# A change to a kernel

A Trainium2 kernel in raw Bass. Each change is traced through the code before it is run; then its result is given, and at the end why.

## The inputs

From the reference program:

~~~python
D_MODEL = 1024
BATCH = 1
SEQ = 512
DEPTH = 2
N_META = 16
N_A_LAYERS = DEPTH // 2
N_B_LAYERS = DEPTH - N_A_LAYERS
NORM_EPS = 1e-6
GDN_QK_HEADS = 8
GDN_V_HEADS = 16
GDN_DK = 128
GDN_DV = 128
GDN_CONV = 4
GDN_CHUNK = 64
GDN_QK_W = GDN_QK_HEADS * GDN_DK
GDN_V_W = GDN_V_HEADS * GDN_DV
GDN_CONV_W = 2 * GDN_QK_W + GDN_V_W
GDN_IN_W = GDN_CONV_W + GDN_V_W + 2 * GDN_V_HEADS
MLA_HEADS = 16
MLA_NOPE = 128
MLA_ROPE = 64
MLA_V = 128
MLA_Q_RANK = 256
MLA_KV_RANK = 128
MLA_QK = MLA_NOPE + MLA_ROPE
MLA_V_W = MLA_HEADS * MLA_V
MLA_IN_W = MLA_Q_RANK + MLA_V_W
ROPE_THETA = 10000.0
Q_BLOCK = 128
DEPTH_2 = 1
CTX_LEN = 256
GRID_W = 64
EPS = 1e-6
MIX_WIDTH = D_MODEL
GLA_WIDTH = MIX_WIDTH // 2
DIFF_WIDTH = MIX_WIDTH - GLA_WIDTH
GLA_HEADS = 4
GLA_DV = GLA_WIDTH // GLA_HEADS
GLA_DK = GLA_DV // 2
GLA_QK = GLA_HEADS * GLA_DK
GLA_GATE_RANK = 16
GLA_GATE_NORM = 16.0
GLA_CHUNK = 64
DIFF_HEADS = 4
DIFF_DV = DIFF_WIDTH // DIFF_HEADS
DIFF_DH = DIFF_DV // 2
def setup_inputs(seed=0):
    out = dict(first_inputs(seed))
    for name, value in second_inputs(seed + 1).items():
        if name != "x":
            out[name + "_2"] = value
    return out
def setup_inputs(seed=0):
    import zlib
    import numpy as np
    out = dict(_drawn_inputs(seed))
    spreads = {}
    factors = {'post_norm': 2.68,
     'gdn_out_norm': 2.867,
     'kv_norm': 4.585,
     'kv_latent_norm': 3.91,
     'mla_q_latent_norm': 8.0,
     'ctx_2': 2.813,
     'b_mod_2': 7.285,
     'norm1_g_2': 8.0,
     'gla_gate_up_2': 3.482,
     'gla_gate_bias_2': 8.0,
     'gla_norm_g_2': 8.0,
     'diff_q_norm_g_2': 8.0,
     'diff_k_norm_g_2': 8.0,
     'diff_lambda_q_2': 64.0,
     'diff_lambda_k_2': 8.0,
     'diff_norm_g_2': 64.0,
     'norm2_g_2': 8.0}
    for name, (base, spread) in spreads.items():
        noise = np.random.default_rng([zlib.crc32(name.encode()), seed]).standard_normal(out[name].shape)
        drawn = base * np.exp(spread * noise) if base else spread * noise
        out[name] = __import__('jax').numpy.asarray(drawn.astype(out[name].dtype))
    for name, factor in factors.items():
        out[name] = (out[name] * factor).astype(out[name].dtype)
    return out
~~~

## The kernel

This version passes the check below. Parts that the changes do not touch are left out, as marked.

~~~python
from contextlib import ExitStack
import concourse.bass as bass
import numpy as np
from concourse import mybir
F32 = mybir.dt.float32
ALU = mybir.AluOpType
ACT = mybir.ActivationFunctionType
AX = mybir.AxisListType
P = 128
D = 1024
KD = D // P
SEQ = 512
# ... lines 13 to 28 left out
CTX = 256
TOK2 = CTX + SEQ
FFN = 2816
KF = FFN // P
# ... lines 33 to 38 left out
    at, out = 0, {}
# ... lines 40 to 46 left out
def _tables():
    c = np.zeros((P, CONST_W), np.float32)
    def put(name, a):
        at, n = CONST[name]
# ... lines 51 to 66 left out
    perm = np.zeros((P, P), np.float32)
# ... lines 68 to 133 left out
class Chain:
    def __init__(self, eng, sem):
        self.eng, self.sem, self.base, self.n = eng, sem, 0, 0
    def link(self, ins):
        ins.then_inc(self.sem, 1)
        self.n += 1
        self.eng.wait_ge(self.sem, self.base + self.n)
# ... lines 141 to 144 left out
def two_blocks(nc, t):
    ctx = ExitStack()
    with ctx:
# ... lines 148 to 154 left out
        big = sb("big", KF * SEQ)
# ... lines 156 to 160 left out
        scr = sb("scr", SCR_N)
        PS = ctx.enter_context(nc.psum_tensor("PS", [P, 8, 512], F32))
        def const(name, rows=P):
            at, n = CONST[name]
            return CT[0:rows, at:at + n]
# ... lines 166 to 176 left out
        def col(name, k=0):
            at = VEC_ROWS[name][0] + k
            return COLS[:, at:at + 1]
# ... lines 180 to 182 left out
        eps = const("eps")[:, 0:1]
        eps128 = const("eps")[:, 1:2]
        one = const("eps")[:, 2:3]
        def halves(bank, rows=P):
            return PS[0:rows, bank:bank + 2, 0:HALF]
        def two(ap):
            return ap.rearrange("p (b n) -> p b n", b=2)
# ... lines 190 to 281 left out
        for k_, x_ in enumerate(SIDE):
# ... lines 283 to 314 left out
        def up(name, n):
            return s[name], n + REUSED.get(name, (None, 0))[1] + (name in CREDITED)
# ... lines 317 to 335 left out
        def gemm_out_pe(pe, n, src, banks, early=None, late=None):
            def rows(m, ks):
# ... lines 338 to 452 left out
        for h_ in range(1, MLA_HEADS):
# ... lines 454 to 498 left out
        def mla_pe(pe):
# ... lines 500 to 571 left out
            def score(n, q):
                j = n % 2
                if q == 0:
                    pe.wait_ge(*up("ex", order_no(n, 2)))
                elif n > 0:
                    pe.wait_ge(*up("ex", order_no(n - 1, 0 if q == 2 else q)))
                x = slice(q * P, (q + 1) * P)
                for a_, b_ in (((0, 272), (272, 528)) if q == 3 else ((0, KEYS[q]),)):
                    mm(scores(q)[:, a_:b_], qn_b[j][:, x], kn_b[j][:, a_:b_], start=True, stop=False)
                    ins = mm(scores(q)[:, a_:b_], qr_b[j][:, x], krr[:, a_:b_], start=False, stop=True)
                ins.then_inc(s["sc"], 1)
            def turn(n, q):
# ... lines 584 to 671 left out
            mm(PS[:, 4, 0:SEQ], const("mean_d"), gacc[:, 0:SEQ], start=True, stop=True).then_inc(s["mo_ms"], 1)
        def mla_act(act):
            A = nc.scalar.activation
            chain = Chain(act, s["act_chain2"])
            link = chain.link
            for k in range(KD):
                act.wait_ge(*up("gres", k + 1))
                A(sqm[:, k, :], hT[:, k, :], ACT.Square).then_inc(s["msq"], 1)
            act.wait_ge(*up("mms", 1))
            link(A(two(mrs), halves(6), ACT.Ln, bias=eps))
            A(mrs, mrs, ACT.Exp, scale=-0.5).then_inc(s["mrstd"], 1)
            act.wait_ge(*up("md_mm", 1))
            A(two(lat0), halves(0), ACT.Copy).then_inc(s["lat"], 1)
            A(two(latsq0), halves(0), ACT.Square).then_inc(s["latsq"], 1)
            for k in range(2):
                act.wait_ge(*up("md_mm", 3 + k))
                A(latq[:, k, :], PS[:, 4 + k, :], ACT.Copy).then_inc(s["lat"], 1)
                A(latsqq[:, k, :], PS[:, 4 + k, :], ACT.Square).then_inc(s["latsq"], 1)
            act.wait_ge(*up("krf", 1))
            A(two(krr), halves(2), ACT.Copy).then_inc(s["krr"], 1)
            act.wait_ge(*up("lms", 1))
            A(two(latr0), halves(0), ACT.Ln, bias=eps).then_inc(s["lrl"], 1)
            A(latrq, PS[:, 4, :], ACT.Ln, bias=eps).then_inc(s["lrl"], 1)
            act.wait_ge(*up("lrl", 1))
            A(latr0, latr0, ACT.Exp, scale=-0.5).then_inc(s["lrs"], 1)
            act.wait_ge(*up("lrl", 2))
            A(latrq, latrq, ACT.Exp, scale=-0.5).then_inc(s["lrs"], 1)
# ... lines 699 to 716 left out
            def soft(n, q):
                k = 4 * (n % 2) + q
                act.wait_ge(*up("mx", order_no(n, q)))
                if n > 0:
                    act.wait_ge(*up("tr", 4 * (n - 1) + (4, 3, 2, 3)[q]))
                A(pr_b[q], scores(q), ACT.Exp, bias=nms[:, k:k + 1], scale=MLA_SCALE, accum_out=psum_[:, k:k + 1])\
                    .then_inc(s["ex"], 1)
# ... lines 724 to 756 left out
            def context(m):
# ... lines 758 to 763 left out
                if m == 5:
                    A(sq2[:, :, 0:CTX], ctxT, ACT.Square).then_inc(s["sq2_d"], 1)
            gemm_out_act(act, "m", yq, lambda ap: ap[:, 0:SEQ], lambda b: PS[:, {0: MOUT[0], 2: MOUT[1], 4: 4}[b], :], context)
        def mla_dve(dve):
            V = nc.vector
            chain = Chain(dve, s["dve_chain2"])
            link = chain.link
# ... lines 771 to 779 left out
            V.tensor_tensor(two(krt), halves(2), two(rope), ALU.mult).then_inc(s["krt"], 1)
# ... lines 781 to 833 left out
        dq = scr[:, 3072:5120].rearrange("p (h n) -> p h n", h=4)
        dk = scr[:, 5120:8192].rearrange("p (h n) -> p h n", h=4)
        dv = scr[:, 8192:11264].rearrange("p (t n) -> p t n", t=6)
        T2 = scr[:, 11264:11264 + TAB2_W - MASK_W]
        acos, asin, starts = T2[:, 0:SEQ], T2[:, SEQ:2 * SEQ], T2[:, 2 * SEQ:2 * SEQ + TOK2]
        masks = CT[:, CONST["incl"][0]:CONST["incl"][0] + MASK_W]
        pmask = masks.rearrange("p (k n) -> p k n", n=32)
        mix = big[:, 0:4096].rearrange("p (k n) -> p k n", k=KD)
# ... lines 842 to 855 stand in the diff
        osq = scr[:, 17664:17664 + SEQ]
        keep = scr[:, 18176:18176 + SEQ]
        dst = scr[:, 19200:19400]
        SQ_MAX = 2.0 ** 64 * (1 - 2.0 ** -24)
        Y = scr[:, 8192:11264].rearrange("p (z k n) -> p z k n", z=2, k=2)
        Yt = big[:, 0:3072].rearrange("p (z k n) -> p z k n", z=2, k=2)
# ... lines 862 to 882 left out
        IN_SLOTS = [(1536, 32, "down"), (256, 256, "gk"), (0, 256, "gq"), (512, 256, "gv"), (768, 256, "gv"),
                    (1568, 256, "dq"), (1824, 256, "dq"), (2080, 256, "dk"), (2336, 256, "dk"), (2592, 256, "dv"),
                    (2848, 256, "dv"), (1024, 256, "gr"), (1280, 256, "gr")]
        IN_TILES = []
        seen = {}
        for n_, (_, w_, kind_) in enumerate(IN_SLOTS):
            for m_ in range(6 if kind_ in ("gv", "dv") else max(w_ // P, 1)):
                IN_TILES.append((n_, kind_, m_, seen.get(kind_, 0)))
                if kind_ not in ("gv", "dv"):
                    seen[kind_] = seen.get(kind_, 0) + 1
            if kind_ in ("gv", "dv"):
                seen[kind_] = seen.get(kind_, 0) + 1
        last_tile = [max(k for k, x in enumerate(IN_TILES) if x[0] == n_) for n_ in range(len(IN_SLOTS))]
# ... lines 896 to 942 stand in the diff
        for x_ in ORDER:
            PAIR_USES += {"lam": lambda x: [("lam", 0, "lam_d", 1)], "glog": lambda x: [("glog", x[1], "glog_e", x[1] + 1)],
                      "diag": lambda x: [("diag", 0, "gmask", 1)],
# ... lines 946 to 953 stand in the diff
                if LV[x_[1]][1] < 5:
                    masked_ += 1
                    PAIR_USES[k_] = x_ + ("gmask", masked_)
                else:
                    copied_ += 1
                    PAIR_USES[k_] = x_ + ("gcopy", copied_)
        PAIR_AT = {x_[0:2]: k_ for k_, x_ in enumerate(PAIR_USES)}
        def pair_bank(what, n):
            return 4 + 2 * (PAIR_AT[what, n] % 2)
# ... lines 963 to 965 left out
        def tile_bank(n):
            return 2 * (n % 2) if n < DV0 else 2 + n % 2
        def b2_sp(sp):
            sp.wait_ge(*up("mout", KD))
            sp.wait_ge(*up("mres", KD))
            def in_slot(n):
                at, w, _ = IN_SLOTS[n]
                sp.dma_start(wslot(n % 4, w), w2v[:, :, at:at + w]).then_inc(s["ii%d" % (n % 4)], 16)
# ... lines 974 to 981 stand in the diff
            sp.dma_start(T2, t["tables2"][:, MASK_W:TAB2_W]).then_inc(s["tab2_in"], 16)
            sp.dma_start(masks, t["tables2"][:, 0:MASK_W]).then_inc(s["tab2_in"], 16)
# ... lines 984 to 988 left out
            for n in range(2):
                sp.dma_start(wslot(n, 256), wo[:, :, 256 * n:256 * n + 256]).then_inc(s["wo_in%d" % n], 16)
            for n in range(2):
                sp.wait_ge(*up("wo_mm", 2 * n + 2))
                sp.dma_start(wslot(n, 256), wo[:, :, 256 * (n + 2):256 * (n + 3)]).then_inc(s["wo_in%d" % n], 16)
# ... lines 994 to 1024 left out
        def b2_pe(pe):
# ... lines 1026 to 1030 left out
            def tile(n, ka, kb):
                sl, kind, m, _ = IN_TILES[n]
                w = wslot(sl % 4, IN_SLOTS[sl][1])
                b = tile_bank(n)
                if ka == 0:
                    pe.wait_ge(*up("ii%d" % (sl % 4), 16 * (sl // 4 + 1)))
                    if n >= 2:
                        pe.wait_ge(*up("te", n - 1))
                    if n in MERGE_NEXT:
                        pe.wait_ge(*up("osr", MERGE_NEXT[n]))
                    if n == 21:
                        pe.wait_ge(*up("snap_d", 10))
                for k in range(ka, kb):
                    if n == 0:
                        pe.wait_ge(*up("xm_d", 2 * k + 2))
                    f = dict(start=(k == 0), stop=(k == KD - 1))
                    if kind in ("gv", "dv"):
                        ins = mm(PS[:, b, 0:256], xm[:, k, m * P:(m + 1) * P], w[:, k, :], **f)
# ... lines 1049 to 1057 stand in the diff
            def pair(what, n):
                last = pair_before(what, n)
                if last:
                    pe.wait_ge(*up(*last))
                return pair_bank(what, n)
            def lam():
                b = pair("lam", 0)
                pe.wait_ge(*up("lam_e", 1))
                mm(PS[:, b, 0:1], const("pm", 2), lame, start=True, stop=True).then_inc(s["lam_mm"], 1)
            def glog(j):
# ... lines 1068 to 1074 stand in the diff
                             down[:, h * TOK2 // 2:(h + 1) * TOK2 // 2], start=True, stop=True)
                ins.then_inc(s["glog"], 1)
            def diag():
                b = pair("diag", 0)
                pe.wait_ge(*up("te", 5))
                for u in range(8):
                    k, c = divmod(u, 4)
                    for r in range(2):
                        rows = slice(64 * r, 64 * r + 64)
# ... lines 1084 to 1088 left out
            def lv_b(n):
# ... lines 1090 to 1094 left out
                blocks = [(a, a) for a in range(4)] if l < 5 else \
                    ([(0, 1), (2, 3)] if z == 0 else [(1, 0), (3, 2)]) if l == 5 else ([(0, 1)] if z == 0 else [(1, 0)])
                for u in range(8):
                    for r in range(2):
                        rows = slice(64 * r, 64 * r + 64)
# ... lines 1100 to 1104 left out
            def ktr(z, part):
# ... lines 1106 to 1111 left out
            def gds(z, n):
# ... lines 1113 to 1115 left out
                if n == 0:
                    pe.wait_ge(*up("te", 17))
# ... lines 1118 to 1124 left out
                ins.then_inc(s["gds"], 1)
            def out(h):
# ... lines 1127 to 1132 left out
                rows = slice(64 * r, 64 * r + 64)
# ... lines 1134 to 1139 left out
            def gms():
                for j in range(2):
                    b = pair("gms", j)
                    pe.wait_ge(*up("gla_sq", 2 * j + 2))
                    for i in range(2):
# ... lines 1145 to 1162 stand in the diff
                    pe.wait_ge(*up("te", 25))
                    pe.wait_ge(*up("drope", 8))
                    pe.wait_ge(*up("dnln", 8))
                for c in range(2):
                    if u >= 1:
                        pe.wait_ge(*up("dex", 2 * (u - 1) + c + 1))
                    r = slice(64 * c, 64 * c + 64)
                    for at, to in ((0, 512), (512, TOK2)):
                        ins = mm(scores128(4 * c)[:, at:to], dq[r, h, q * P:(q + 1) * P], dk[r, h, at:to], start=True,
                                 stop=True)
                    ins.then_inc(s["dsc"], 1)
            def turn(u):
# ... lines 1175 to 1181 left out
            def value(u):
                h = u // 4
                pe.wait_ge(*up("dat", u + 1))
                pe.wait_ge(*up("te", 31 if h < 2 else 37))
# ... lines 1186 to 1189 left out
            def merge_a(h):
                pe.wait_ge(*up("osq", h + 1))
                pe.wait_ge(*up("te", MERGE_TE[h]))
                if h >= 1:
                    pe.wait_ge(*up("osr", h))
                mm(PS[:, MERGE_BANK[h], :], ones, osq, start=True, stop=True).then_inc(s["oss"], 1)
            def rows_out(m, ks):
                sl = m // 2
                for k in ks:
                    ins = mm(PS[:, MBANK[m % 4], :], wslot(sl % 2, 256)[:, k, (m % 2) * P:(m % 2 + 1) * P], mix[:, k, :],
# ... lines 1200 to 1214 stand in the diff
            pe.wait_ge(*up("dmerge", 4))
            for m in range(4):
                rows_out(m, range(4, KD))
            for m in range(4, KD):
                pe.wait_ge(*up("wo_in%d" % (m // 2 % 2), 32))
                pe.wait_ge(*up("x1_d", m - 3))
                rows_out(m, range(KD))
            for k in range(KD):
# ... lines 1223 to 1234 stand in the diff
            with pe.Fori(0, KF // 2) as i:
                ffn(i, 0)
                ffn(i, 1)
# ... lines 1238 to 1245 left out
            def turn(i, j):
# ... lines 1247 to 1258 left out
        def b2_act(act):
            A = nc.scalar.activation
            chain = Chain(act, s["act_chain3"])
            link = chain.link
            for k in range(KD):
                act.wait_ge(*up("mres", k + 1))
                A(sq2[:, k, CTX:TOK2], hx[:, k, :], ACT.Square).then_inc(s["sq2_d"], 1)
# ... lines 1266 to 1268 left out
            A(rs2, rs2, ACT.Exp, scale=-0.5).then_inc(s["rs2_d"], 1)
            for k in range(KD):
                for c in range(2):
                    act.wait_ge(*up("mt_d", 2 * k + c + 1))
                    x = slice(CTX, TOK2) if c == 0 else slice(0, CTX)
                    A(xm[:, k, x], mtmp[:, k, x], ACT.Identity, bias=modb[:, MSH1 + k, c:c + 1]).then_inc(s["xm_d"], 1)
            act.wait_ge(*up("lam_s", 1))
            A(lame, lame, ACT.Exp).then_inc(s["lam_e"], 1)
            def tile(n, ka, kb):
                if kb < KD:
                    return
                sl, kind, m, idx = IN_TILES[n]
# ... lines 1281 to 1288 stand in the diff
                elif kind == "gq":
                    ins = A(gq[:, idx, :], PS[:, b, :], ACT.Copy, scale=0.125)
                elif kind == "gr":
                    if n == GR0:
                        act.wait_ge(*up("gfin", 1))
                    ins = A(gr[:, idx, :], PS[:, b, :], ACT.Copy)
                elif kind == "dq":
# ... lines 1296 to 1303 stand in the diff
                b = pair_bank("glog", j)
                act.wait_ge(*up("glog", j + 1))
                A(two(Y[:, z, k, :]), PS[:, b:b + 2, 0:TOK2 // 2], ACT.Identity, bias=gbias[:, j:j + 1]).then_inc(s["glog_e"], 1)
            def sig_a(z):
                act.wait_ge(*up("gabs", z + 1))
                link(A(Yt[:, z], Yt[:, z], ACT.Exp))
                A(Yt[:, z], Yt[:, z], ACT.Ln, bias=one).then_inc(s["gln"], 1)
            def kd_a(z):
                act.wait_ge(*up("gde", 2 * z + 1))
                A(kdd, kdd, ACT.Exp).then_inc(s["gdx"], 1)
                A(gdec[:, z], cum[:, z, :, (P - 1 if z == 0 else 0)::P], ACT.Exp).then_inc(s["gdx"], 1)
                A(qdec[:, z], cum[:, z, :, CTX:TOK2], ACT.Exp).then_inc(s["gdx"], 1)
            def ktr(z, part):
                b = pair_bank("ktr", 2 * z + part)
                act.wait_ge(*up("gktr", 2 * z + part + 1))
                act.wait_ge(*up(*(("gds", 5) if z == 1 else ("gscan", 4))))
                A(knat2[:, 6 * part:6 * part + 6, :].rearrange("p (b u) n -> p b (u n)", b=2), PS[:, b:b + 2, 0:3 * P],
                  ACT.Copy).then_inc(s["knat2_d"], 1)
            def lv_a(n):
                act.wait_ge(*up("gexp_in", n + 1))
                A(Elv[n % 2], Elv[n % 2], ACT.Exp).then_inc(s["gexp"], 1)
            def lv_c(n):
# ... lines 1326 to 1335 left out
            def out(h):
                b = pair_bank("out", h)
                act.wait_ge(*up("gla_o", h + 1))
                A(oG[:, h, :], PS[:, b, :], ACT.Copy)
                A(gsq2[:, h * SEQ:(h + 1) * SEQ], PS[:, b, :], ACT.Square).then_inc(s["gla_sq"], 1)
            def gms():
                for j in range(2):
                    b = pair_bank("gms", j)
                    act.wait_ge(*up("gla_ms", j + 1))
                    A(gsq2[:, 2 * j * SEQ:2 * (j + 1) * SEQ].rearrange("p (b n) -> p b n", b=2), PS[:, b:b + 2, :], ACT.Ln, bias=eps)\
# ... lines 1346 to 1365 stand in the diff
                        act.wait_ge(*up("gla_o", 4))
                    A(E_b[u % 2][c], scores128(4 * c)[:, 0:TOK2], ACT.Exp, bias=dst[:, 4 * (u % 2) + c:4 * (u % 2) + c + 1],
                      scale=0.125, accum_out=dst[:, 8 + 4 * (u % 2) + c:9 + 4 * (u % 2) + c]).then_inc(s["dex"], 1)
            def turn(u):
# ... lines 1370 to 1372 left out
                A(aT_b[u % 2], scores128(6)[:, 0:TOK2], ACT.Copy).then_inc(s["dat"], 1)
            def value(u):
                h, q = divmod(u, 4)
                act.wait_ge(*up("dpv", u + 1))
                A(mix[:, 4 + h, q * P:(q + 1) * P], PS[:, 7, 256:384], ACT.Copy).then_inc(s["doe"], 1)
            def gated():
                act.wait_ge(*up("te", NT_IN))
                A(gr, gr, ACT.Silu).then_inc(s["gsil"], 1)
            def merge_b(h):
                act.wait_ge(*up("oss_d", h + 1))
# ... lines 1383 to 1389 stand in the diff
            for k in range(KD):
                act.wait_ge(*up("x1_d", k + 1))
                A(sq3[:, k, :], hx[:, k, :], ACT.Square).then_inc(s["sq3_d"], 1)
            act.wait_ge(*up("ms3", 1))
            link(A(rs3, PS[:, 6, :], ACT.Ln, bias=eps))
            A(rs3, rs3, ACT.Exp, scale=-0.5).then_inc(s["rs3_d"], 1)
            for k in range(KD):
                act.wait_ge(*up("mt3_d", k + 1))
                A(xm2[:, k, :], mt3[:, k, :], ACT.Identity, bias=modb[:, MSH2 + k, 0:1]).then_inc(s["xm2_d"], 1)
# ... lines 1399 to 1403 left out
            with act.Fori(0, KD // 2) as i:
                for j in range(2):
                    act.wait_ge(*up("xo_tr", i * 2 + j + 1))
                    act.wait_ge(*up("out_st", i * 32))
                    A(ob[j], PS[:, 4 + j, :], ACT.Copy).then_inc(s["ob_d"], 1)
        def b2_dve(dve):
            V = nc.vector
            chain = Chain(dve, s["dve_chain3"])
            link = chain.link
            TT = V.tensor_tensor
            dve.wait_ge(*up("side_ev", SIDES))
            link(TT(modb, modb, cols("bmod").rearrange("p (t o) -> p t o", o=1).broadcast_to([P, 48, 2]), ALU.add))
            link(V.tensor_scalar(A1, modb[:, MSC1:MSC1 + KD, :], 1.0, None, ALU.add))
            link(V.tensor_scalar(A2, modb[:, MSC2:MSC2 + KD, 0], 1.0, None, ALU.add))
            TT(A1, A1, cols("n1g").rearrange("p (t o) -> p t o", o=1).broadcast_to([P, KD, 2]), ALU.mult)
# ... lines 1419 to 1425 stand in the diff
                    x = slice(CTX, TOK2) if c == 0 else slice(0, CTX)
# ... lines 1427 to 1433 stand in the diff
                dve.wait_ge(*up("lam_mm", 1))
                V.tensor_scalar(nlam, PS[:, pair_bank("lam", 0), 0:1], 0.2, -1.0, ALU.add, ALU.mult).then_inc(s["lam_d"], 1)
            def sig_a(z):
                dve.wait_ge(*up("glog_e", 2 * z + 2))
                link(V.tensor_scalar(Yt[:, z], Y[:, z], -1.0, None, ALU.mult))
                TT(Yt[:, z], Yt[:, z], Y[:, z], ALU.min).then_inc(s["gabs"], 1)
            def sig_b(z):
# ... lines 1441 to 1448 left out
            def kd_a(z):
# ... lines 1450 to 1456 left out
            def kd_b(z):
                dve.wait_ge(*up("gdx", 3 * z + 1))
                TT(kdd, kdd, gk, ALU.mult).then_inc(s["kdd_d"], 1)
                dve.wait_ge(*up("gdx", 3 * z + 3))
                TT(qdec[:, z], qdec[:, z], gq, ALU.mult).then_inc(s["gde"], 1)
# ... lines 1462 to 1466 left out
            def lv_a(n):
# ... lines 1468 to 1475 left out
                TT(E[:, :, :, ki, :], ref, cx[:, :, :, ki, :], ALU.subtract).then_inc(s["gexp_in"], 1)
            def lv_b(n):
# ... lines 1478 to 1480 left out
                TT(E[:, :, :, ki, :], E[:, :, :, ki, :], v(gk[:, :, CTX:TOK2])[:, :, :, ki, :], ALU.mult).then_inc(s["gqk"], 1)
# ... lines 1482 to 1485 left out
            def diag():
                dve.wait_ge(*up("gpair", 1))
                masked(pair_bank("diag", 0), 10, ATc).then_inc(s["gmask"], 1)
            def lv_c(n):
# ... lines 1490 to 1493 left out
                masked(pair_bank("lv", n), 5 * z + l, ATt).then_inc(s["gmask"], 1)
                dve.wait_ge(*up("gmask", 5 * z + l + 2))
                link(TT(ATc, ATc, ATt, ALU.add))
            def blocks():
# ... lines 1498 to 1501 left out
            def gds(z, n):
# ... lines 1503 to 1506 left out
                dve.wait_ge(*up("gds", i + 1))
# ... lines 1508 to 1520 left out
            def gms():
                og_ = oG.rearrange("p k n -> p (k n)")
                dve.wait_ge(*up("gla_r", 1))
                V.scalar_tensor_tensor(out=og_, in0=og_, scalar=col("glan"), in1=gsq2, op0=ALU.mult, op1=ALU.mult)\
                    .then_inc(s["gfin"], 1)
            def gated():
                og_ = oG.rearrange("p k n -> p (k n)")
# ... lines 1528 to 1546 stand in the diff
                    link(V.tensor_reduce(m, scores128(4 * c)[:, 0:TOK2], AX.X, ALU.max))
                    V.tensor_scalar(dst[:, 4 * (u % 2) + c:4 * (u % 2) + c + 1], m, -0.125, None, ALU.mult)\
                        .then_inc(s["dmx"], 1)
            def mixture(u):
                dve.wait_ge(*up("dex", 2 * u + 2))
# ... lines 1552 to 1558 left out
                V.scalar_tensor_tensor(out=E_b[u % 2][0], in0=E_b[u % 2][1], scalar=rr[:, 1:2], in1=E_b[u % 2][0],
                                       op0=ALU.mult, op1=ALU.add).then_inc(s["da"], 1)
            def merge_a(h):
                om = mix[:, 4 + h, :]
                dve.wait_ge(*up("doe", 4 * h + 4))
                if h > 0:
                    dve.wait_ge(*up("dmerge", h))
                link(V.tensor_scalar(osq, om, SQ_MAX, -SQ_MAX, ALU.min, ALU.max))
# ... lines 1567 to 1575 stand in the diff
                link(TT(osq, osq, keep, ALU.mult))
                V.scalar_tensor_tensor(out=om, in0=om, scalar=dng, in1=osq, op0=ALU.mult, op1=ALU.mult)\
# ... lines 1578 to 1585 stand in the diff
                dve.wait_ge(*up("wo_mm", m + 1))
                V.scalar_tensor_tensor(out=hx[:, m, :], in0=PS[:, MBANK[m % 4], :], scalar=modb[:, MG1 + m, 0:1],
                                       in1=hx[:, m, :], op0=ALU.mult, op1=ALU.add).then_inc(s["x1_d"], 1)
# ... lines 1589 to 1607 left out
        def _(sp):
# ... lines 1609 to 1679 left out
        def _(pe):
# ... lines 1681 to 1943 left out
        def _(act):
# ... lines 1945 to 2159 left out
        def _(dve):
# ... lines 2161 to 2423 left out
~~~

## The check

Each version is built for the chip and then run in the instruction-level simulator with its race detector on. The run must end, and the outputs must be finite and agree with the reference within bounds. A version can fail by a data race, a semaphore race, a deadlock, NaN or inf, wrong values, a read of memory that it has not written, or a refusal by the build. The simulator fills memory that was never written with NaN and refuses most reads of bytes that still belong to an earlier tile.

## Change 1, to the kernel above

~~~diff
--- before.py
+++ after.py
@@ -842,14 +842,15 @@
         gr = big[:, 4096:6144].rearrange("p (k n) -> p k n", k=4)
         gq = big[:, 6144:7168].rearrange("p (k n) -> p k n", k=2)
         gk = big[:, 7168:8704].rearrange("p (k n) -> p k n", k=2)
-        down = big[0:32, 8704:9472]
-        gup = big[0:32, 9472:9984].rearrange("p (z n) -> p z n", z=2)
+        down = big[:, 8704:9472]
+        gup = big[:, 9472:9984].rearrange("p (z n) -> p z n", z=2)
         gbias = vecs[:, 2 * P:2 * P + 4]
         lamq, lamk, lamp = big[0:2, 9988:10052], big[0:2, 10052:10116], big[0:2, 10116:10180]
         lame = big[0:2, 10180:10181]
-        q2_b = [scr[:, 9728 + k * TOK2:9728 + (k + 1) * TOK2] for k in range(2)]
-        tiles8 = [(dq[:, k, :], q2_b[k % 2][:, 0:SEQ], SEQ, "dqn") for k in range(4)] + \
-                 [(dk[:, k, :], q2_b[k % 2], TOK2, "dkn") for k in range(4)]
+        q2_b = [big[:, 2048:2048 + TOK2], big[:, 2048 + TOK2:2048 + 2 * TOK2], big[:, 4096:4096 + TOK2],
+                big[:, 4096 + TOK2:4096 + 2 * TOK2]]
+        tiles8 = [(dq[:, k, :], big[:, 2048 + k * SEQ:2048 + (k + 1) * SEQ], SEQ, "dqn") for k in range(4)] + \
+                 [(dk[:, k, :], q2_b[k], TOK2, "dkn") for k in range(4)]
         rtmp = const("ropeq")[:, 0:SEQ]
         E_b = [[scr[:, 13056 + (2 * b + c) * TOK2:13056 + (2 * b + c + 1) * TOK2] for c in range(2)] for b in range(2)]
         aT_b = [scr[:, 16128 + b * TOK2:16128 + (b + 1) * TOK2] for b in range(2)]
@@ -896,47 +897,57 @@
         NT_IN = len(IN_TILES)
         LV = [(z_, l_) for z_ in range(2) for l_ in range(7)]
         DV0, GR0 = 25, 37
-        ORDER = [("tile", 0, 0, KD), ("tile", 1, 0, KD), ("glog", 0), ("glog", 1), ("glog", 2), ("glog", 3),
-                 ("tile", 2, 0, KD), ("lam",), ("sig_a", 0), ("sig_a", 1), ("tile", 3, 0, KD), ("sig_b", 0), ("kd_a", 0),
-                 ("tile", 4, 0, KD), ("sig_b", 1), ("diag",)]
+        ORDER = [("tile", 0, 0, KD), ("tile", 1, 0, 4), ("glog", 0), ("glog", 1), ("sig_a", 0), ("tile", 1, 4, 8), ("glog", 2),
+                 ("glog", 3), ("sig_a", 1), ("tile", 2, 0, KD), ("sig_b", 0), ("tile", 3, 0, KD), ("kd_a", 0),
+                 ("tile", 4, 0, KD), ("lv_a", 0), ("sig_b", 1), ("diag",)]
         for n_ in range(16):
-            if n_ < 14:
+            if 1 <= n_ < 14:
                 ORDER += [("lv_a", n_)]
             if 1 <= n_ < 15:
                 ORDER += [("lv_b", n_ - 1)]
             if n_ < 12:
                 ORDER += [("tile", 5 + n_, 0, KD)]
             else:
-                ORDER += [("tile", 17 + (n_ - 12) // 2, 4 * (n_ % 2), 4 * (n_ % 2) + 4)]
-            ORDER += {0: [("kd_b", 0)], 1: [("ktr", 0, 0), ("ktr", 0, 1)], 3: [("kd_a", 1)], 5: [("kd_b", 1)],
-                      12: [("gds", 0, 0)], 13: [("gds", 0, 1)], 14: [("gds", 0, 2)], 15: [("gds", 0, 3)]}.get(n_, [])
+                ORDER += [("gds", 0, n_ - 12), ("tile", 17 + (n_ - 12) // 2, 4 * (n_ % 2), 4 * (n_ % 2) + 4)]
+            ORDER += {0: [("kd_b", 0)], 1: [("ktr", 0, 0), ("ktr", 0, 1)], 3: [("kd_a", 1)], 5: [("kd_b", 1)]}.get(n_, [])
             if n_ >= 2:
                 ORDER += [("lv_c", n_ - 2)]
-        ORDER += [("tile", 19, 0, 4), ("gds", 0, 4), ("blocks",), ("tile", 19, 4, 8), ("ktr", 1, 0), ("ktr", 1, 1),
-                  ("tile", 20, 0, 4), ("gds", 1, 0), ("gds", 1, 1), ("tile", 20, 4, 8), ("gds", 1, 2), ("gds", 1, 3),
-                  ("gds", 1, 4), ("tile", 21, 0, KD), ("out", 0), ("out", 1), ("out", 2), ("out", 3), ("tile", 22, 0, KD),
-                  ("gms",)]
-        for n_, tile_ in enumerate(((23, 0, 4), (23, 4, 8), (24, 0, 4), (24, 4, 8), (25, 0, 8), (26, 0, 8), (27, 0, 8))):
-            ORDER += [("tile",) + tile_, ("norm_a", n_)] + ([("norm_b", n_ - 1)] if n_ else [])
-        ORDER += [("norm_a", 7), ("norm_b", 6), ("norm_b", 7), ("tile", 28, 0, 8), ("score", 0), ("tile", 29, 0, 8),
-                  ("tile", 30, 0, 8)]
+        ORDER += [("gds", 0, 4), ("sq", 0), ("tile", 19, 0, 4), ("blocks",), ("ktr", 1, 0), ("ktr", 1, 1), ("tile", 19, 4, 8),
+                  ("lam",), ("ms", 0), ("gds", 1, 0), ("tile", 20, 0, 4), ("ln", 0), ("gds", 1, 1), ("gds", 1, 2),
+                  ("tile", 20, 4, 8), ("nx", 0), ("gds", 1, 3), ("gds", 1, 4), ("sq", 1), ("tile", 21, 0, 4), ("perm", 0),
+                  ("out", 0), ("out", 1), ("ms", 1), ("ln", 1), ("tile", 21, 4, 8), ("out", 2), ("out", 3), ("nx", 1),
+                  ("tile", 22, 0, 4), ("perm", 1), ("gms",), ("tile", 22, 4, 8), ("sq", 2), ("tile", 23, 0, 4), ("ms", 2),
+                  ("ln", 2), ("tile", 23, 4, 8), ("nx", 2), ("tile", 24, 0, 4), ("perm", 2), ("tile", 24, 4, 8), ("sq", 3),
+                  ("tile", 25, 0, 8), ("ms", 3), ("ln", 3), ("tile", 26, 0, 8), ("nx", 3), ("tile", 27, 0, 8), ("perm", 3),
+                  ("tile", 28, 0, 8), ("score", 0), ("soft", 0), ("tile", 29, 0, 8), ("tile", 30, 0, 8)]
         halves_ = [("tile", 31 + k_ // 2, 4 * (k_ % 2), 4 * (k_ % 2) + 4) for k_ in range(20)]
-        upto_ = [3 * u_ // 2 for u_ in range(9)] + [14, 15, 16, 18, 19, 20, 20, 20]
+        upto_ = [3 * u_ // 2 for u_ in range(9)] + [14, 15, 16, 17, 18, 19, 20, 20]
         for u_ in range(16):
             h_ = halves_[upto_[u_]:upto_[u_ + 1]]
             if u_ < 15:
                 ORDER += [("score", u_ + 1)]
-            ORDER += h_[:1] + [("mixture", u_), ("turn", u_)] + h_[1:]
+            ORDER += [("mixture", u_), ("turn", u_)]
+            if u_ < 15:
+                ORDER += [("soft", u_ + 1)]
+            if u_ % 4 == 2 and u_ > 4:
+                ORDER += [("merge_c", u_ // 4 - 1)]
+            ORDER += h_[:1] + [("value", u_)] + h_[1:]
             if u_ % 4 == 0 and u_ > 0:
+                ORDER += [("merge_a", u_ // 4 - 1)]
+            if u_ % 4 == 1 and u_ > 4:
                 ORDER += [("merge_b", u_ // 4 - 1)]
-            ORDER += [("value", u_)]
             if u_ == 14:
                 ORDER += [("gated",)]
-            if u_ % 4 == 3 and u_ < 15:
-                ORDER += [("merge_a", u_ // 4)]
-        ORDER += [("mixed",), ("merge_a", 3), ("merge_b", 3)]
-        MERGE_BANK, MERGE_TE, MERGE_NEXT = (3, 2, 3, 2), (34, 37, 40, 41), {35: 1, 38: 2}
+        ORDER += [("mixed", 0), ("merge_a", 3), ("merge_b", 3), ("merge_c", 3), ("mixed", 1), ("mixed", 2), ("mixed", 3)]
         MBANK = (0, 1, 4, 5)
+        MERGE_BANK, MERGE_TE, MERGE_NEXT, begun_ = [], [], {}, 0
+        for x_ in ORDER:
+            if x_[0] == "tile" and x_[3] == KD:
+                begun_ += 1
+            if x_[0] == "merge_a":
+                MERGE_BANK.append(2 + (begun_ + 1) % 2)
+                MERGE_TE.append(begun_)
+                MERGE_NEXT[begun_ + 1] = x_[1] + 1
         tiles_ = [x for x in ORDER if x[0] == "tile" and x[2] == 0]
         assert [x[1] for x in tiles_] == list(range(NT_IN))
         PAIR_USES = []
@@ -946,8 +957,9 @@
                       "ktr": lambda x: [("ktr", 2 * x[1] + x[2], "knat2_d", 2 * x[1] + x[2] + 1)],
                       "lv_b": lambda x: [("lv", x[1])] + [], "out": lambda x: [("out", x[1], "gla_sq", x[1] + 1)],
                       "gms": lambda x: [("gms", 0, "gla_l", 1), ("gms", 1, "gla_l", 2)],
-                      "norm_a": lambda x: [("ms", x[1], "dnln", x[1] + 1)],
-                      "norm_b": lambda x: [("perm", x[1], "drope", x[1] + 1)]}.get(x_[0], lambda x: [])(x_)
+                      "ms": lambda x: [("ms", x[1], "dnln", 2 * x[1] + 2)] if x[1] < 2 else
+                      [("ms", n_, "dnln", n_ - 1) for n_ in (2 * x[1] - 2, 2 * x[1] - 1)],
+                      "perm": lambda x: [("perm", x[1], "drope", 2 * x[1] + 2)]}.get(x_[0], lambda x: [])(x_)
         masked_, copied_ = 1, 0
         for k_, x_ in enumerate(PAIR_USES):
             if x_[0] == "lv":
@@ -974,8 +986,10 @@
             for n in range(4):
                 in_slot(n)
             sp.wait_ge(*up("gzero", 1))
-            for z in range(2):
-                sp.dma_start(gup[16 * z:16 * z + 16, z, :], t["gla_gate_up_2"][0, z]).then_inc(s["small_in"], 16)
+            for a in range(4):
+                for z in range(2):
+                    at = 32 * a + 16 * z
+                    sp.dma_start(gup[at:at + 16, z, :], t["gla_gate_up_2"][0, z]).then_inc(s["small_in"], 16)
             sp.dma_start(lamq, t["diff_lambda_q_2"][0]).then_inc(s["small_in"], 16)
             sp.dma_start(lamk, t["diff_lambda_k_2"][0]).then_inc(s["small_in"], 16)
             sp.wait_ge(*up("xm_d", 16))
@@ -1049,9 +1063,11 @@
                     elif kind in ("gq", "gr", "dq"):
                         ins = mm(PS[:, b, :], w[:, k, m * P:(m + 1) * P], xm[:, k, CTX:TOK2], **f)
                     else:
-                        rows = 32 if kind == "down" else P
+                        a, rows = (32 * (k % 4), 32) if kind == "down" else (0, P)
+                        if kind == "down":
+                            f = dict(start=(k < 4), stop=(k >= 4))
                         for h in range(2):
-                            ins = mm(PS[0:rows, b + h, 0:TOK2 // 2], w[:, k, m * rows:(m + 1) * rows],
+                            ins = mm(PS[a:a + rows, b + h, 0:TOK2 // 2], w[:, k, m * rows:(m + 1) * rows],
                                      xm[:, k, h * TOK2 // 2:(h + 1) * TOK2 // 2], **f)
                 if kb == KD:
                     ins.then_inc(s["ti"], 1)
@@ -1068,7 +1084,7 @@
                 b = pair("glog", j)
                 z, k = divmod(j, 2)
                 if j == 0:
-                    pe.wait_ge(*up("small_in", 64))
+                    pe.wait_ge(*up("small_in", 160))
                     pe.wait_ge(*up("te", 1))
                 for h in range(2):
                     ins = mm(PS[:, b + h, 0:TOK2 // 2], gup[:, z, k * P:(k + 1) * P],
@@ -1145,18 +1161,25 @@
                         h = 2 * j + i
                         ins = mm(PS[:, b + i, :], const("mean_128"), gsq2[:, h * SEQ:(h + 1) * SEQ], start=True, stop=True)
                     ins.then_inc(s["gla_ms"], 1)
-            def norm_a(n):
-                b = pair("ms", n)
-                _, q2, w, _ = tiles8[n]
-                pe.wait_ge(*up("dnsq", n + 1))
-                for h in range(2):
-                    ins = mm(PS[:, b + h, 0:w // 2], const("mean_64"), q2[:, h * w // 2:(h + 1) * w // 2], start=True, stop=True)
-                ins.then_inc(s["dnms"], 1)
-            def norm_b(n):
-                b = pair("perm", n)
-                x, _, w, _ = tiles8[n]
-                pe.wait_ge(*up("dnx", n + 1))
-                mm(PS[:, b, :], const("perm"), x[:, w - SEQ:w], start=True, stop=True).then_inc(s["dperm"], 1)
+            def ms(j):
+                for n in (2 * j, 2 * j + 1):
+                    _, q2, w, _ = tiles8[n]
+                    pe.wait_ge(*up("dnsq", n + 1))
+                    if j < 2:
+                        b = (pair("ms", j) if n == 2 * j else pair_bank("ms", j)) + n % 2
+                        ins = mm(PS[:, b, :], const("mean_64"), q2, start=True, stop=True)
+                    else:
+                        b = pair("ms", n - 2)
+                        for h in range(2):
+                            ins = mm(PS[:, b + h, 0:w // 2], const("mean_64"), q2[:, h * w // 2:(h + 1) * w // 2], start=True,
+                                     stop=True)
+                    ins.then_inc(s["dnms"], 1)
+            def perm(j):
+                b = pair("perm", j)
+                for n in (2 * j, 2 * j + 1):
+                    x, _, w, _ = tiles8[n]
+                    pe.wait_ge(*up("dnx", n + 1))
+                    mm(PS[:, b + n % 2, :], const("perm"), x[:, w - SEQ:w], start=True, stop=True).then_inc(s["dperm"], 1)
             def score(u):
                 h, q = divmod(u, 4)
                 if u == 0:
@@ -1200,15 +1223,15 @@
                              start=(k == 0), stop=(k == KD - 1))
                 if ks[-1] == KD - 1:
                     ins.then_inc(s["wo_mm"], 1)
-            def mixed():
-                pe.wait_ge(*up("mix_d", 1))
-                pe.wait_ge(*up("dex", 32))
-                for m in range(4):
-                    pe.wait_ge(*up("wo_in%d" % (m // 2), 16))
-                    rows_out(m, range(4))
+            def mixed(m):
+                if m == 0:
+                    pe.wait_ge(*up("mix_d", 1))
+                    pe.wait_ge(*up("dex", 32))
+                pe.wait_ge(*up("wo_in%d" % (m // 2), 16))
+                rows_out(m, range(4))
             skip = lambda *a: None
             part = {"tile": tile, "lam": lam, "glog": glog, "diag": diag, "lv_b": lv_b, "ktr": ktr, "gds": gds, "out": out,
-                    "gms": gms, "norm_a": norm_a, "norm_b": norm_b, "score": score, "turn": turn, "value": value,
+                    "gms": gms, "ms": ms, "perm": perm, "score": score, "turn": turn, "value": value,
                     "merge_a": merge_a, "mixed": mixed}
             for x in ORDER:
                 part.get(x[0], skip)(*x[1:])
@@ -1223,12 +1246,13 @@
                 pe.wait_ge(*up("sq3_d", k + 1))
                 ins = mm(PS[:, 6, :], const("mean_d"), sq3[:, k, :], start=(k == 0), stop=(k == KD - 1))
             ins.then_inc(s["ms3"], 1)
-            pe.wait_ge(*up("xm2_d", KD))
             def ffn(i, j):
                 pe.wait_ge(*up("fi%d" % j, i * 32 + 32))
                 pe.wait_ge(*up("hid_d", i * 2))
                 for g in range(2):
                     for k in range(KD):
+                        if j == 0 and g == 0:
+                            pe.wait_ge(*up("xm2_d", k + 1))
                         ins = mm(PS[:, 2 * j + g, :], wslot(2 + j, 256)[:, k, g * P:(g + 1) * P], xm2[:, k, :],
                                  start=(k == 0), stop=(k == KD - 1))
                     ins.then_inc(s["fi_mm"], 1)
@@ -1281,8 +1305,8 @@
                 act.wait_ge(*up("ti", n + 1))
                 b = tile_bank(n)
                 if kind == "dv":
-                    if n == 28:
-                        act.wait_ge(*up("dnx", 8))
+                    if n == DV0:
+                        act.wait_ge(*up("gds", 10))
                     ins = A(dv[:, m, idx * 256:(idx + 1) * 256], PS[:, b, 0:256], ACT.Copy)
                 elif kind == "gv":
                     ins = A(gv[:, m, idx * 256:(idx + 1) * 256], PS[:, b, 0:256], ACT.Copy)
@@ -1296,8 +1320,7 @@
                     ins = A(dq[:, idx, :], PS[:, b, :], ACT.Copy)
                 else:
                     o = down if kind == "down" else (gk if kind == "gk" else dk)[:, idx, :]
-                    rows = 32 if kind == "down" else P
-                    ins = A(two(o), PS[0:rows, b:b + 2, 0:TOK2 // 2], ACT.Copy)
+                    ins = A(two(o), PS[:, b:b + 2, 0:TOK2 // 2], ACT.Copy)
                 ins.then_inc(s["te"], 1)
             def glog(j):
                 z, k = divmod(j, 2)
@@ -1346,20 +1369,30 @@
                         .then_inc(s["gla_l"], 1)
                 act.wait_ge(*up("gla_l", 2))
                 A(gsq2, gsq2, ACT.Exp, scale=-0.5).then_inc(s["gla_r"], 1)
-            def norm_a(n):
-                x, q2, w, _ = tiles8[n]
-                b = pair_bank("ms", n)
-                if n == 0:
-                    act.wait_ge(*up("gds", 10))
-                if n >= 2:
-                    act.wait_ge(*up("dnx", n - 1))
-                act.wait_ge(*up("te", 18 + n))
-                A(q2, x, ACT.Square).then_inc(s["dnsq"], 1)
-                act.wait_ge(*up("dnms", n + 1))
-                A(two(q2), PS[:, b:b + 2, 0:w // 2], ACT.Ln, bias=eps).then_inc(s["dnln"], 1)
-                act.wait_ge(*up("dnln", n + 1))
-                A(q2, q2, ACT.Exp, scale=-0.5).then_inc(s["dnr"], 1)
-            def score(u):
+            def sq(j):
+                if j == 2:
+                    act.wait_ge(*up("dnx", 4))
+                if j == 3:
+                    act.wait_ge(*up("gfin", 1))
+                for n in (2 * j, 2 * j + 1):
+                    x, q2, _, _ = tiles8[n]
+                    act.wait_ge(*up("te", 18 + n))
+                    A(q2, x, ACT.Square).then_inc(s["dnsq"], 1)
+            def ln(j):
+                for n in (2 * j, 2 * j + 1):
+                    _, q2, w, _ = tiles8[n]
+                    act.wait_ge(*up("dnms", n + 1))
+                    if j < 2:
+                        ins = A(q2, PS[:, pair_bank("ms", j) + n % 2, :], ACT.Ln, bias=eps)
+                    else:
+                        b = pair_bank("ms", n - 2)
+                        ins = A(two(q2), PS[:, b:b + 2, 0:w // 2], ACT.Ln, bias=eps)
+                    ins.then_inc(s["dnln"], 1)
+                for n in (2 * j, 2 * j + 1):
+                    _, q2, _, _ = tiles8[n]
+                    act.wait_ge(*up("dnln", n + 1))
+                    A(q2, q2, ACT.Exp, scale=-0.5).then_inc(s["dnr"], 1)
+            def soft(u):
                 for c in range(2):
                     act.wait_ge(*up("dmx", 2 * u + c + 1))
                     if u < 2:
@@ -1383,7 +1416,7 @@
                 A(osq, PS[:, MERGE_BANK[h], :], ACT.Sqrt, bias=const("eps")[:, 3:4], scale=2.0 ** -9).then_inc(s["osr"], 1)
             skip = lambda *a: None
             part = {"tile": tile, "glog": glog, "sig_a": sig_a, "kd_a": kd_a, "ktr": ktr, "lv_a": lv_a, "lv_c": lv_c,
-                    "out": out, "gms": gms, "norm_a": norm_a, "score": score, "turn": turn, "value": value, "gated": gated,
+                    "out": out, "gms": gms, "sq": sq, "ln": ln, "soft": soft, "turn": turn, "value": value, "gated": gated,
                     "merge_b": merge_b}
             for x in ORDER:
                 part.get(x[0], skip)(*x[1:])
@@ -1419,7 +1452,7 @@
             TT(A2, A2, cols("n2g"), ALU.mult)
             link(V.tensor_scalar(dng, col("diffn"), 0.8 * 2.0 ** -6, None, ALU.mult))
             dve.wait_ge(*up("mres", KD))
-            V.memset(big[0:32, 9472:9984], 0.0).then_inc(s["gzero"], 1)
+            V.memset(big[:, 9472:9984], 0.0).then_inc(s["gzero"], 1)
             dve.wait_ge(*up("rs2_d", 1))
             for k in range(KD):
                 for c in range(2):
@@ -1427,7 +1460,7 @@
                     src = hx[:, k, :] if c == 0 else ctxT[:, k, :]
                     V.scalar_tensor_tensor(out=mtmp[:, k, x], in0=src, scalar=A1[:, k, c:c + 1], in1=rs2[:, x],
                                            op0=ALU.mult, op1=ALU.mult).then_inc(s["mt_d"], 1)
-            dve.wait_ge(*up("small_in", 64))
+            dve.wait_ge(*up("small_in", 160))
             link(TT(lamp, lamq, lamk, ALU.mult))
             V.tensor_reduce(lame, lamp, AX.X, ALU.add).then_inc(s["lam_s"], 1)
             def lam():
@@ -1528,19 +1561,23 @@
                 dve.wait_ge(*up("gsil", 1))
                 dve.wait_ge(*up("gfin", 1))
                 TT(og_, og_, gr.rearrange("p k n -> p (k n)"), ALU.mult).then_inc(s["mix_d"], 1)
-            def norm_b(n):
-                x, q2, w, g = tiles8[n]
-                dve.wait_ge(*up("dnr", n + 1))
-                V.scalar_tensor_tensor(out=x, in0=x, scalar=col(g), in1=q2, op0=ALU.mult, op1=ALU.mult)\
-                    .then_inc(s["dnx"], 1)
-                xs = x[:, w - SEQ:w]
-                dve.wait_ge(*up("dperm", n + 1))
-                if n > 0:
-                    dve.wait_ge(*up("drope", n))
-                TT(rtmp, PS[:, pair_bank("perm", n), :], asin, ALU.mult)
-                link(TT(xs, xs, acos, ALU.mult))
-                TT(xs, xs, rtmp, ALU.add).then_inc(s["drope"], 1)
-            def score(u):
+            def nx(j):
+                for n in (2 * j, 2 * j + 1):
+                    x, q2, _, g = tiles8[n]
+                    dve.wait_ge(*up("dnr", n + 1))
+                    V.scalar_tensor_tensor(out=x, in0=x, scalar=col(g), in1=q2, op0=ALU.mult, op1=ALU.mult)\
+                        .then_inc(s["dnx"], 1)
+            def perm(j):
+                for n in (2 * j, 2 * j + 1):
+                    x, _, w, _ = tiles8[n]
+                    xs = x[:, w - SEQ:w]
+                    dve.wait_ge(*up("dperm", n + 1))
+                    if n > 0:
+                        dve.wait_ge(*up("drope", n))
+                    TT(rtmp, PS[:, pair_bank("perm", j) + n % 2, :], asin, ALU.mult)
+                    link(TT(xs, xs, acos, ALU.mult))
+                    TT(xs, xs, rtmp, ALU.add).then_inc(s["drope"], 1)
+            def soft(u):
                 for c in range(2):
                     dve.wait_ge(*up("dsc", 2 * u + c + 1))
                     m = dst[:, 16 + c:17 + c]
@@ -1567,9 +1604,10 @@
                 V.scalar_tensor_tensor(out=osq, in0=osq, scalar=2.0 ** -10, in1=osq, op0=ALU.mult, op1=ALU.mult)\
                     .then_inc(s["osq"], 1)
             def merge_b(h):
-                om = mix[:, 4 + h, :]
                 dve.wait_ge(*up("oss", h + 1))
                 V.tensor_scalar(keep, PS[:, MERGE_BANK[h], :], 2.0 ** 118 * (1 - 2.0 ** -20), None, ALU.is_lt).then_inc(s["oss_d"], 1)
+            def merge_c(h):
+                om = mix[:, 4 + h, :]
                 dve.wait_ge(*up("osr", h + 1))
                 dve.wait_ge(*up("oss_d", h + 1))
                 link(V.reciprocal(osq, osq))
@@ -1578,8 +1616,8 @@
                     .then_inc(s["dmerge"], 1)
             skip = lambda *a: None
             part = {"lam": lam, "sig_a": sig_a, "sig_b": sig_b, "kd_a": kd_a, "kd_b": kd_b, "lv_a": lv_a, "lv_b": lv_b,
-                    "diag": diag, "lv_c": lv_c, "blocks": blocks, "gds": gds, "gms": gms, "gated": gated, "norm_b": norm_b,
-                    "score": score, "mixture": mixture, "merge_a": merge_a, "merge_b": merge_b}
+                    "diag": diag, "lv_c": lv_c, "blocks": blocks, "gds": gds, "gms": gms, "gated": gated, "nx": nx, "perm": perm,
+                    "soft": soft, "mixture": mixture, "merge_a": merge_a, "merge_b": merge_b, "merge_c": merge_c}
             for x in ORDER:
                 part.get(x[0], skip)(*x[1:])
             for m in range(KD):
~~~

### Trace

1. Hunks in order.
- Aliases: `down` and `gup` grow from 32 to 128 partitions of `big`; `tiles8`/`q2_b` scratch moves from scr 9728.. to big 2048:4096 and 4096:5632.
- ORDER is rewritten: `lv_a 0` and `lam` move, norm_a/norm_b become sq/ms/ln/nx/perm, score splits from soft, merges split into a/b/c, MERGE_* are computed.
- PAIR_USES: new "ms" and "perm" entries.
- SP: eight `gup` DMAs.
- PE: `down` matmul by quadrants, `small_in` 160, `ms`, `perm`, `mixed(m)`, per-k `xm2_d` wait.
- ACT: `gds` 10 wait at DV0, 128-row `down` copy, `sq`, `ln`, `soft`.
- DVE: wider memset, 160, `nx`, `perm`, `soft`, `merge_c`.

2. Down projection. `a, rows = (32 * (k % 4), 32)`, `start=(k < 4), stop=(k >= 4)`. k=0 writes partitions 0:32 of b and b+1 with start; k=3 writes 96:128 with start; k=4 adds onto 0:32; k=7 adds onto 96:128. Could the start at k=1 clear k=0's sum? The Trainium skill's PSUM page gives the clear as bank × the 32-partition quadrants written, so each start hits its own quadrant. Offsets 0/32/64/96 are legal column tiles. Both banks have all 128 rows written before ACT copies `PS[:, b:b+2, 0:384]`.

3. Down's consumer. `glog` contracts 128 rows of `gup[:, z, ...]` against `down`. `gup` is zeroed on all rows, then DMAs fill rows 32a+16z..+16 for a=0..3. The four partial sums (k, k+4) thus meet the same weights, and the contraction adds them. DMA count: 8 + 2 lambda = 10, times 16 = 160; both printed consumers wait 160. SP waits `gzero` first. Closed.

4. New scratch. dq tiles 0..3 use 2048+512k; dk tiles 4,5 use 2048:2816 and 2816:3584; dk 6,7 use 4096:4864, 4864:5632. Does sq(2) overwrite live dq scratch? It waits `dnx` 4, and nx is the last q2 reader. Does sq(3) hit `gsq2`, which may share `gr`'s columns? It waits `gfin` 1, the last gsq2 reader. Later writers: value(0) puts mix head 4 at 2048.., gr tile 37 at 4096... Both follow PE score(0), which waits `drope` 8, after every nx. What lies in big 2048:4096 just before sq(0), besides Yt, sits in the left-out alias lines; it is not guessed at.

5. dv destination. `dv` shares scr 8192:11264 with Y. The removed `gds` 10 wait of norm_a(0) reappears at `if n == DV0`, ahead of every dv copy on ACT. The old `dnx` 8 wait at n=28 guarded q2 in scr 9728+, which has gone. Closed.

6. Pair releases. With ktr(1,0) at index i: lam i+2, ms0 +3, perm0 +4, out0 +5, out1 +6, ms1 +7, out2 +8, out3 +9, perm1 +10, gms0 +11, gms1 +12, ms2 +13, ms3 +14, perm2 +15, ms4 +16, ms5 +17, perm3 +18. Each use reuses the bank of the one two before. out0 waits `dnln` 2, out3 `dnln` 4, gms1 `drope` 4, ms2 `gla_l` 1.

7. The entry `("ms", n_, "dnln", n_ - 1)` looks low. ms2 serves tile n=4, whose Ln raises `dnln` to 5, yet the entry says 1; ms4 (n=6) needs 7, says 3. Can PE overwrite a bank ACT still reads? perm2 takes ms2's bank, but waits `dnx` 5 before its first matmul: that follows `dnr` 5, which ACT issues only after waiting `dnln` 5. ms4 takes ms3's bank, but PE has already passed `dnx` 6 in perm(2), hence `dnln` 6. perm3 takes ms4's bank after `dnx` 7. ms5's bank goes to the attention stage, and score(0) waits `dnln` 8. The weak number is covered at every reuse.

8. ms and perm inside one pair: for j<2 the two matmuls use b and b+1, so Ln on one and PE on the other touch different banks. perm's odd matmul writes b+1 while DVE reads b. `rtmp` reuse waits `drope` n.

9. te counts: sq(0) needs te 18, 19 (tiles 17, 18, complete by n_=15); sq(1) 20, 21 after tile 20's second half; sq(2) 22, 23 after tile 22; sq(3) 24, 25 after tile 24. All precede in ACT order, so no cycle.

10. Merges. upto_ = 0,1,3,4,6,7,9,10,12,14,15,16,17,18,19,20,20. At u=4, halves 0..6 are issued: begun_=34, tile 34 half open in bank 2; merge bank 2+35%2=3, te 34, tile 35 waits `osr` 1. Tile 35 starts as half 8 at u=5, before merge_b(0) in ORDER. Does PE hang there? PE has no merge_b; ACT and DVE reach theirs needing turn(5), tile 34's second half, value(5), score(6) and merge_a(0), all issued earlier on PE. No cycle. u=8: begun 38, bank 3, tile 38 is bank 2; tile 39 waits `osr` 2. u=12: begun 40, bank 3. Tail: 41, bank 2. merge_c(0,1,2) at u=6,10,14 precede merge_a(1), (2), (3), so the `dmerge` waits are met, and `keep` is consumed before its rewrite.

11. Soft: ACT soft(u+1) follows ACT turn(u), so E_b[(u+1)%2], read by turn(u-1), is free. dst's bias slots are rewritten after mixture(u) waits `dex` 2u+2. PE score(u+1) waits `dex` of u. Closed.

12. sig/lv order: sig_a(0) needs `glog_e` 2, issued just before. lv_a(0) now precedes sig_b(1); the buffer of `Elv` is in left-out lines, while its inputs for z=0 come from sig_b(0), which is earlier. lam on PE waits `lam_e`; perm0 waits `lam_d`; nlam's reader comes later.

13. FFN: with xm2_d waited k by k in the j=0, g=0 pass, later passes follow on PE. Banks 0..3 are safe since `sq3_d` 8 follows all `x1_d`, and `dmerge` 4 precedes. mixed(0) fills bank 0 after `dex` 32 while merge 3 uses bank 2.

14. Weighing: no printed line gives a fault. The riskiest access is PE's reuse of the ms banks under the low `dnln` credit, closed by `pe.wait_ge(*up("dnx", n + 1))` in perm. The residue is the unseen contents of big 2048:4096 and of `Elv`. The forecast is a pass.

Verdict before the run: it passes the check (chance of passing: 77 in 100).

### Result

The version passed the check. It also gave the right result on a Trainium2 chip.

## Why change 1 passed

A near version produced NaN or inf:

~~~text
NonfiniteError: scr has 65536 nonfinite elements, 100%
~~~

From that version to this one:

~~~diff
--- before.py
+++ after.py
@@ -938,5 +938,5 @@
                 ORDER += [("merge_b", u_ // 4 - 1)]
             if u_ == 14:
-                ORDER += [("merge_c", 2), ("gated",)]
+                ORDER += [("gated",)]
         ORDER += [("mixed", 0), ("merge_a", 3), ("merge_b", 3), ("merge_c", 3), ("mixed", 1), ("mixed", 2), ("mixed", 3)]
         MBANK = (0, 1, 4, 5)
~~~

The `ORDER` list must schedule each `merge_c` exactly once, because its body is not repeatable. It does `V.reciprocal(osq, osq)` in place, multiplies by `keep`, scales `om` in place and increments `dmerge`. In the passing version `if u_ % 4 == 2 and u_ > 4:` gives heads 0, 1 and 2 at u = 6, 10 and 14, and the tail gives head 3. Each call follows its own `merge_b`, and those of heads 0, 1 and 2 come before the next `merge_a`, which waits `dmerge` h.

The near version also had `("merge_c", 2)` beside `("gated",)` at u = 14, so head 2 ran twice. Its waits, `osr` 3 and `oss_d` 3, were already met and could not hold the repeat. The second pass took the reciprocal of `osq` after it had been multiplied by `keep`; where `keep` is 0 that is the reciprocal of zero. The message counts 65536 nonfinite elements in `scr`, which is 128 × 512, the size of `osq`. It does not name the instruction. That `keep` was 0 across the whole tile is likely, not printed.

The rule comes from the code: the waits are "at least" counts and do not guard against a duplicate call. The extra increment would also bring `dmerge` to 4 before `merge_c(3)`, which `pe.wait_ge(*up("dmerge", 4))` would accept; that effect was not run separately.

The trace in hindsight. The forecast was right. Step 10 decided the place the near run broke: it lists `merge_c` 0, 1 and 2 at u = 6, 10 and 14, ahead of `merge_a` 1, 2 and 3, with head 3 in the tail. It did not say that a repeated call would be fatal, and step 14 put the main risk in the ms banks instead; steps 6 and 7 recount correctly.

Step 4 on big 2048:4096 and on `gsq2`, and step 12 on `Elv` and the inputs of `lv_a(0)`, rested on left-out lines. The pass settles those for the simulator, and the chip gave the right result.

To carry over. When a change splits a stage into parts placed by a schedule list, count how often each part occurs per head: an in-place part such as `merge_c` must run once, and its at-least waits do not stop a second run.
